# A change to a kernel

A Trainium2 kernel in raw Bass. Each change is traced through the code before it is run; then its result is given, and at the end why.

## The inputs

From the reference program:

~~~python
D_MODEL = 1024
BATCH = 1
SEQ = 128
DEPTH = 1
DEC_BATCH = 1
DEC_SEQ = 1024
PAST_LEN = 128
GRID_W = 64
GLA_HEADS = 4
GLA_KEY = D_MODEL // 2
GLA_VAL = D_MODEL
GLA_DK = GLA_KEY // GLA_HEADS
GLA_DV = GLA_VAL // GLA_HEADS
GATE_RANK = 16
GLA_TAU = 16.0
GLA_CHUNK = 64
S5_WIDTH = D_MODEL
S5_GROUP = 16
S5_GROUPS = S5_WIDTH // S5_GROUP
S5_STATE = 64
S5_CHUNK = 128
LRU_WIDTH = 3 * D_MODEL // 2
LRU_BLOCK = 128
LRU_BLOCKS = LRU_WIDTH // LRU_BLOCK
LRU_CONV = 4
LRU_C = 8.0
MLP_HIDDEN = 4 * D_MODEL
ALPHA = (2.0 * DEPTH) ** 0.25
BETA = (8.0 * DEPTH) ** -0.25
IN_WIDTHS = (GLA_KEY, GLA_KEY, GLA_VAL, GLA_VAL, 2 * GATE_RANK, S5_WIDTH, LRU_WIDTH, LRU_WIDTH, 3 * D_MODEL)
IN_COLS = sum(IN_WIDTHS)
kernel_name = "hybrid_gla_s5_rglru_flow_step"
F32 = jnp.float32
~~~

The reference program's inputs, by name, type and shape:

~~~text
x_prompt: float32 [1, 128, 1024]
x_sample: float32 [1, 1024, 1024]
state_gla: float32 [1, 1, 2, 4, 128, 256]
state_s5_re: float32 [1, 1, 2, 64, 64]
state_s5_im: float32 [1, 1, 2, 64, 64]
state_lru: float32 [1, 1, 2, 1536]
c: float32 [1, 1024]
c_ctx: float32 [1024]
w_ada: float32 [1, 1024, 6144]
b_ada: float32 [1, 6144]
w_in: float32 [1, 1024, 10272]
gla_w_gate: float32 [1, 2, 16, 512]
gla_b_gate: float32 [1, 2, 512]
gla_norm_g: float32 [1, 1024]
s5_lam_re: float32 [1, 2, 64, 64]
s5_lam_im: float32 [1, 2, 64, 64]
s5_log_step: float32 [1, 2, 64]
s5_b_re: float32 [1, 64, 64, 16]
s5_b_im: float32 [1, 64, 64, 16]
s5_c_re: float32 [1, 64, 16, 64]
s5_c_im: float32 [1, 64, 16, 64]
s5_d: float32 [1, 1024]
s5_w_glu: float32 [1, 1024, 1024]
lru_conv_w: float32 [1, 4, 1536]
lru_conv_b: float32 [1, 1536]
lru_w_a: float32 [1, 2, 12, 128, 128]
lru_b_a: float32 [1, 2, 1536]
lru_w_i: float32 [1, 2, 12, 128, 128]
lru_b_i: float32 [1, 2, 1536]
lru_lam: float32 [1, 2, 1536]
w_br_gla: float32 [1, 1024, 1024]
w_br_s5: float32 [1, 1024, 1024]
w_br_lru: float32 [1, 1536, 1024]
w_out: float32 [1, 1024, 1024]
ln1_g: float32 [1, 1024]
ln1_b: float32 [1, 1024]
ln2_g: float32 [1, 1024]
ln2_b: float32 [1, 1024]
w_mlp_in: float32 [1, 1024, 4096]
w_mlp_out: float32 [1, 4096, 1024]
~~~

## The kernel

This version passes the check below. Parts that the changes do not touch are left out, as marked.

~~~python
from contextlib import ExitStack
import numpy as np
import concourse.bass as bass
from concourse import mybir
F32 = mybir.dt.float32
F32R = mybir.dt.float32r
I32 = mybir.dt.int32
ALU = mybir.AluOpType
ACT = mybir.ActivationFunctionType
P = 128
D = 1024
KD = D // P
TC = 128
TS = 1024
T = TC + TS
NB = 3
# ... lines 17 to 21 left out
HEADS = 4
# ... lines 23 to 27 left out
NPAIR = T // P
# ... lines 29 to 31 left out
NMOD1 = 2 * KD
# ... lines 33 to 38 left out
GROUPS = 64
S5P = 64
S5I = 16
SCH = 8
NCH = T // SCH
NCC = TC // SCH
NCS = TS // SCH
# ... lines 46 to 48 left out
UW = 1024
PROJ0 = 7
AHEAD = 3
# ... lines 52 to 57 stand in the diff
(PC_W, PC_B, PC_BA, PC_BI, PC_C, PC_H0, PC_NEG, PC_NEG2) = (0, 4, 5, 7, 9, 11, 13, 15)
NPC = 17
class Chain:
    def __init__(self, eng, sem, i=0, per=0):
        self.eng, self.sem, self.base, self.per, self.n = eng, sem, i * per, per, 0
# ... lines 63 to 65 left out
    def sync(self):
        self.eng.wait_ge(self.sem, self.base + self.n)
# ... lines 68 to 80 left out
class Early:
    COLS = 4 * T + HEADS * DK + 4 * HEADS + NPAIR + T // 2 + 2 * UW
    def __init__(self, nc, ctx):
        def sb(name, shape, dt=F32):
            return ctx.enter_context(nc.sbuf_tensor(name, shape, dt))
# ... lines 86 to 91 left out
        self.hi, self.lo = sb("gla_hi", [P, UW], F32R), sb("gla_lo", [P, UW], F32R)
class Core:
    def __init__(self, nc, ctx, dram):
        self.nc, self.ctx, self.dram = nc, ctx, dram
        self.zero = ctx.enter_context(nc.sbuf_tensor("zero", [P, 1], F32))[:, 0:1]
        self.psum = ctx.enter_context(nc.psum_tensor("bank", [P, 8 * 512], F32))
        self.bank = [self.psum[:, i * 512:(i + 1) * 512] for i in range(8)]
        self.stage, self.sems = 1, []
# ... lines 100 to 105 stand in the diff
    def end_stage(self):
        self.nc.clear_and_free_semaphores(self.sems)
        self.nc.all_engine_barrier()
        self.stage, self.sems = self.stage + 1, []
def low_parts(pool, lo, raw, hi):
    for x in range(0, UW, UW // 4):
        part = slice(x, x + UW // 4)
        ins = pool.tensor_tensor(lo[:, part], raw[:, part], hi[:, part].bitcast(F32), ALU.subtract)
    return ins
class Stream:
    def __init__(self, core, name):
        self.core = core
        self.raw, self.hi, self.lo = [r[:] for r in core.raw], core.hi, core.lo
        self.raw_in = [core.sem(f"{name}_raw_in{s}") for s in range(2)]
        self.hi_done = core.sem(f"{name}_hi_done")
        self.split_done = core.sem(f"{name}_split_done")
        self.proj_done = core.sem(f"{name}_proj_done")
        self.bank_free = [core.sem(f"{name}_bank_free{s}") for s in range(2)]
    def prime(self, sync):
        sync.sem_inc(self.split_done, 2)
# ... lines 126 to 128 left out
    def load(self, sync, u, par, src, width=UW):
        sync.wait_ge(self.split_done, u + 1)
        sync.dma_start(self.raw[par][:, 0:width], src).then_inc(self.raw_in[par], 16)
    def split(self, pool, u, par, q, groups_before, width=UW, used=None):
        pool.wait_ge(self.raw_in[par], 16 * q + 16)
# ... lines 134 to 138 left out
        pool.tensor_tensor(self.hi[par][:, w], self.raw[par][:, w], self.core.zero.to_broadcast([P, width]),
                           ALU.add).then_inc(self.hi_done, 1)
        pool.wait_ge(self.hi_done, u + 1)
        pool.tensor_tensor(self.lo[par][:, w], self.raw[par][:, w], self.hi[par][:, w].bitcast(F32),
                           ALU.subtract).then_inc(self.split_done, 1)
    def split_hi(self, act, u, par, q, used):
        act.wait_ge(self.raw_in[par], 16 * q + 16)
        if used is not None:
            act.wait_ge(used[0], used[1])
        act.activation(self.hi[par][:], self.raw[par], ACT.Copy).then_inc(self.hi_done, 1)
    def split_lo(self, pool, u, par):
        pool.wait_ge(self.hi_done, u + 1)
        low_parts(pool, self.lo[par], self.raw[par], self.hi[par]).then_inc(self.split_done, 1)
    def project(self, pe, u, par, q, rhi, rlo, set_=None, nk=KD, k0=0, wait_split=True, start=True, stop=True,
                free=None):
        set_ = par if set_ is None else set_
        if wait_split:
            pe.wait_ge(self.split_done, u + 3)
        for b in range(NB):
            if start:
                sem, base = free or (self.bank_free[set_], 3 * q)
                pe.wait_ge(sem, base + b + 1)
# ... lines 161 to 168 left out
def modulate_and_lru(core, hhi, hlo, mod, lctx, gctx):
    nc, dram = core.nc, core.dram
    with ExitStack() as ctx:
        ctx.callback(core.end_stage)
        def sb(name, shape, dt=F32):
            return ctx.enter_context(nc.sbuf_tensor(name, shape, dt))
        def sem(name):
            return core.sem(name)
        NSR, NSC = 4, 5
        S = Stream(core, "lru")
        with ExitStack() as early:
            def tmp_sb(name, shape):
                return early.enter_context(nc.sbuf_tensor(name, shape, F32))
# ... lines 182 to 184 left out
            crow = tmp_sb("crow", [P, 2, D])
# ... lines 186 to 199 left out
        at = [sb(f"at{d}", [P, T]) for d in range(2)]
# ... lines 201 to 210 left out
        bada = sb("bada", [P, NMOD1])
# ... lines 212 to 225 left out
        cvec_in, small_in, crow_in, silu_done, row_used, col_used, pos_done, h_done, hi_done, lo_done = (
            sem(n) for n in ("cvec_in", "small_in", "crow_in", "silu_done", "row_used", "col_used", "pos_done", "h_done", "hi_done",
# ... lines 228 to 237 left out
        with nc.Block() as block:
            @block.sync
            def _(sync):
                sync.sem_inc(S.split_done, 2)
# ... lines 242 to 264 left out
                def store_y(i):
                    sync.wait_ge(y_done, i + 1)
                    sync.dma_start(dram["y_lru"][i + 1], y[:]).then_inc(y_out, 16)
                sync.dma_start(csilu[:], dram["cvec"]).then_inc(cvec_in, 16)
                load_col(0)
                sync.dma_start(crow[:].rearrange("p c d -> p (c d)"),
                               dram["crow"].rearrange("c d -> (c d)").partition_broadcast(P)).then_inc(crow_in, 16)
# ... lines 272 to 276 left out
                sync.dma_start(bada[:], dram["bada"][:, 0:NMOD1]).then_inc(small_in, 16)
# ... lines 278 to 310 left out
                sync.dma_start(dram["new_lru"], fin[:]).then_inc(fin_out, 16)
                sync.wait_ge(fin_out, 16)
                sync.wait_ge(y_out, 16 * LBLK)
                sync.wait_ge(S.split_done, 2 + NEXT + AHEAD_UNITS)
# ... lines 315 to 318 left out
            def _(pool):
# ... lines 320 to 333 left out
                pool.wait_ge(S.hi_done, NEXT + 4)
                low_parts(pool, pre.lo, S.raw[1], pre.hi).then_inc(S.split_done, 1)
                pool.wait_ge(S.hi_done, NEXT + 5)
                low_parts(pool, S.lo[1], S.raw[0], S.hi[1]).then_inc(S.split_done, 1)
            @block.tensor
            def _(pe):
                def band(u, b, out):
                    cols = slice(b * BW, (b + 1) * BW)
                    if b == 0:
                        pe.wait_ge(S.split_done, u + 3)
# ... lines 344 to 409 left out
            def _(act):
# ... lines 411 to 417 left out
                def gates_hi(i):
                    if i < LBLK:
# ... lines 420 to 422 left out
                        act.activation(lw_hi[:], lw_raw[:], ACT.Copy).then_inc(lw_hi_done, 1)
# ... lines 424 to 442 left out
                def high_part(i):
# ... lines 444 to 447 left out
                    act.activation(xc_hi[:, TC:T], xc[i % 2][:, XCS:XCS + TS], ACT.Copy).then_inc(xh_done, 1)
                def sigmoids(i, first, count):
                    for g in range(first, first + count):
# ... lines 451 to 454 left out
                        dst = rt[d] if q % 2 == 0 else it[d]
# ... lines 456 to 477 left out
                act.wait_ge(crow_in, 16)
                act.activation(crow[:], crow[:], ACT.Silu).then_inc(silu_done, 1)
                unit_hi(0)
                for n in range(NB * KD):
                    b, k = divmod(n, KD)
                    act.wait_ge(h_done, n + 1)
                    act.activation(hhi[:, k, b * BW:(b + 1) * BW], h[n % 4][:], ACT.Copy).then_inc(hi_done, 1)
# ... lines 485 to 545 left out
            def _(dve):
# ... lines 547 to 611 left out
                def modulation():
# ... lines 613 to 632 left out
                    for n in range(NB * KD + 1):
                        if n < NB * KD:
# ... lines 635 to 637 left out
                            lo, hi = b * BW, (b + 1) * BW
# ... lines 639 to 678 left out
def gla(core, hhi, hlo, pre, lam):
    nc, dram = core.nc, core.dram
    with ExitStack() as ctx:
        ctx.callback(core.end_stage)
        def sb(name, shape, dt=F32):
            return ctx.enter_context(nc.sbuf_tensor(name, shape, dt))
        def sem(name):
            return core.sem(name)
        S = Stream(core, "gla")
# ... lines 688 to 721 left out
        y_out = [sem(f"y_out{b}") for b in range(NB)]
# ... lines 723 to 726 left out
        LAST = HEADS - 1
# ... lines 728 to 732 left out
        UNITS = [("glr", 0, 0), ("q", 0, 0), ("k", 0, 0), ("v", 0, 0), ("v", 0, 1)]
# ... lines 734 to 837 left out
        with nc.Block() as block:
# ... lines 839 to 910 left out
            def _(pe):
# ... lines 912 to 1004 left out
                pe.wait_ge(S.split_done, u0 + 3)
# ... lines 1006 to 1018 left out
            def _(act):
                st = Chain(act, act_s)
                def unit_hi(u):
                    act.wait_ge(S.raw_in[u % 2], 16 * (u // 2) + 16)
                    if u in USED:
                        act.wait_ge(USED[u][1], USED[u][2])
                    act.activation(whi[SLOT[u]][:], S.raw[u % 2], ACT.Copy).then_inc(S.hi_done, 1)
                def evac_band(n):
# ... lines 1027 to 1040 left out
                    elif h == LAST:
                        act.wait_ge(o_mm, NSTEP * LAST + NPAIR)
# ... lines 1043 to 1124 left out
            def _(dve):
# ... lines 1126 to 1175 left out
                def collect(h, s):
                    d, n = STEPS[s]
                    dve.wait_ge(o_mm, NSTEP * h + s + 1)
                    if d == 0 and n % NB == 0 and h >= 2:
                        dve.wait_ge(y_out[n // NB], 32 * (h - 1))
# ... lines 1181 to 1186 left out
                def advance(h, s):
# ... lines 1188 to 1193 left out
                    dst = end_state(s)
                    if n == 0:
# ... lines 1196 to 1201 left out
                        at = NPAIR - 1 if d else 1
# ... lines 1203 to 1299 left out
G4 = 4
NBT = GROUPS // G4
LAGS = SCH + 1
KW = SCH * S5I
def s5_and_gates(core, hhi, hlo, lam):
    nc, dram = core.nc, core.dram
    with ExitStack() as ctx:
        ctx.callback(core.end_stage)
        def sb(name, shape, dt=F32):
            return ctx.enter_context(nc.sbuf_tensor(name, shape, dt))
        def sem(name):
            return core.sem(name)
        H1, H2 = slice(0, S5P), slice(S5P, P)
        UNITS_U, UNITS_G = KD, 3 * KD
        UNITS = UNITS_U + UNITS_G
# ... lines 1315 to 1317 left out
        LAST = NBT
        RESET = (NCC, NCS)
        S = Stream(core, "s5")
        S.raw, S.hi, S.lo = S.raw[::-1], S.hi[::-1], S.lo[::-1]
# ... lines 1322 to 1328 left out
        fins = sb("s5_fins", [P, 2, GROUPS])
# ... lines 1330 to 1333 left out
        with ExitStack() as early:
            def tmp_sb(name, shape):
                return early.enter_context(nc.sbuf_tensor(name, shape, F32))
# ... lines 1337 to 1373 left out
        yb = [sb(f"yb{s}", [P, G4, NCH]) for s in range(2)]
        kst = [sb(f"kst{s}", [32, G4, KW]) for s in range(2)]
        v = sb("s5v", [P, 2, G4, NCH])
        (p_in, act_p, trig, dve_s, pw_done, pq_done, bb_done, lag_mm, lag_done, lag_out, tab_done, tab_in0, tab_in1,
         band_done, band_free, item_done, item_free, w_done, w_free, wt_done, ca_done, pool_s, coef_done, bblk_done,
         scan_done, rot_done, fin_s, hn_done, kd_out, y_out0, y_out1, fin_out, const_done) = (
            sem(n) for n in (
                "p_in", "act_p", "trig", "dve_s", "pw_done", "pq_done", "bb_done", "lag_mm", "lag_done", "lag_out",
                "tab_done", "tab_in0", "tab_in1", "band_done", "band_free", "item_done", "item_free", "w_done", "w_free",
                "wt_done", "ca_done", "pool_s", "coef_done", "bblk_done", "scan_done", "rot_done", "fin_s", "hn_done",
                "kd_out", "y_out0", "y_out1", "fin_out", "const_done"))
        blk_clear = sem("blk_clear")
        tab_out = [sem(f"tab_out{s}") for s in range(2)]
        ub_in = [sem(f"ub_in{s}") for s in range(3)]
        wia_in = [sem(f"wia_in{s}") for s in range(2)]
# ... lines 1389 to 1394 stand in the diff
            return bank[:, :, 0:2 * NCH].rearrange("p b (g c) -> p b g c", c=NCH)
        def two(ap):
            return ap.rearrange("p (b g) c -> p b g c", b=2)
        def v3(ap, a):
            return ap.rearrange("p (g a i) -> p g a i", g=G4, a=a)
        def bands(n, slot):
            per = [4 if k < 14 else 3 for k in range(LAST)] + [0]
            per[LAST] = NB * UNITS_G - LEAD - sum(per)
            first = BANDS_U + LEAD + sum(per[:n])
            cut = [first, first + 1, first + 2, first + 3, first + per[n]] if n < LAST else [first + per[n]] * 5
# ... lines 1405 to 1410 stand in the diff
            if n + 1 < NBT:
                T_ITEM.append(count)
                count += 2
            if n < NBT:
                K_ITEM.append(count)
                count += 1
            if n:
                Y_ITEM.append(count)
                count += 2
        with nc.Block() as block:
            @block.sync
            def _(sync):
                S.prime(sync)
                sync.sem_inc(S.split_done, 2)
                sync.sem_inc(S.hi_done, 2)
                for par in range(2):
                    sync.sem_inc(S.raw_in[par], 16)
                sync.sem_inc(band_done, 3 + U_AHEAD)
# ... lines 1429 to 1448 left out
                def store_tab(q):
                    sync.wait_ge(tab_done, q + 1)
                    dst = dram["s5_tab"][4 * q:4 * q + 4].rearrange("b p x g c -> p x b (g c)")
                    src = tabq[q % 2][:].rearrange("p x (b g) c -> p x b (g c)", b=4)
                    for x in range(2):
                        sync.dma_start(dst[:, x], src[:, x]).then_inc(tab_out[q % 2], 16)
# ... lines 1455 to 1480 left out
                sync.wait_ge(lag_out, 16)
                sync.sem_inc(const_done, 1)
# ... lines 1483 to 1491 stand in the diff
                        load_u(n + 1)
                        if n >= 1:
                            sync.wait_ge(rot_done, n)
                        load_tab(n + 1)
                    if n < NBT:
                        sync.wait_ge(item_free, K_ITEM[n] + 1)
                        kd = dram["kd"][n * G4:(n + 1) * G4].rearrange("g j d i -> j g (d i)")
                        ks = kst[n % 2]
                        sync.dma_start(kd[:, :, SCH * S5I:(2 * SCH - 1) * S5I],
                                       ks[0:S5I, :, 0:(SCH - 1) * S5I]).then_inc(kd_out, 16)
                        sync.dma_start(kd[:, :, 0:(SCH - 1) * S5I],
# ... lines 1503 to 1512 stand in the diff
                            sync.wait_ge(item_done, Y_ITEM[n - 2] + 1 + 1)
# ... lines 1514 to 1524 stand in the diff
                st = Chain(pool, pool_s)
                def input_weights(n):
                    gs = slice(n * G4, (n + 1) * G4)
# ... lines 1528 to 1532 left out
                    w4 = [v3(wt[c][:], SCH) for c in range(2)]
                    x4 = v3(wtmp[:], SCH)
                    wsb = [pww[c][:, gs, :].unsqueeze(3).to_broadcast([P, G4, SCH, S5I]) for c in range(2)]
                    bbb = [bb[c][:, gs, :].unsqueeze(2).to_broadcast([P, G4, SCH, S5I]) for c in range(2)]
# ... lines 1537 to 1554 left out
                for n in range(LAST + 1):
                    if n == 0:
                        input_weights(1)
                    splits(bands(n, 0))
                    splits(bands(n, 1))
                    if n + 2 < NBT:
# ... lines 1561 to 1566 stand in the diff
                    u, b = divmod(n, NB)
                    par = u % 2
                    if b == 0:
                        pe.wait_ge(S.split_done, u + 3)
# ... lines 1571 to 1574 left out
                    for k in range(KD):
                        w = slice(k * P, (k + 1) * P)
                        for x, (wts, r) in enumerate(((S.hi, hhi), (S.hi, hlo), (S.lo, hhi))):
                            mm = pe.matmul(out, wts[par][:, w], r[:, k, cols],
                                           start=(k == 0 and x == 0), stop=(k == KD - 1 and x == 2))
                    mm.then_inc(band_done, 1)
                def item(k):
                    if k >= 2:
                        pe.wait_ge(item_free, k - 1)
# ... lines 1584 to 1592 left out
                def inputs(n):
                    pe.wait_ge(item_free, T_ITEM[n] + 1 + 1)
# ... lines 1595 to 1665 left out
            def _(act):
# ... lines 1667 to 1677 left out
                def input_powers(c):
                    act.activation(pww[c][H1, :, ::-1], pw[c][H1, 0:SCH, :].rearrange("p l g -> p g l"), ACT.Copy)
                    act.activation(pww[c][H2], pw[c][H2, 0:SCH, :].rearrange("p l g -> p g l"), ACT.Copy).then_inc(pq_done, 1)
                def output_powers(c):
                    act.activation(pq[c][H1], pw[c][H1].rearrange("p l g -> p g l"), ACT.Copy)
                    act.activation(pq[c][H2, :, 0:1], pw[c][H2, 0:1, :].rearrange("p l g -> p g l"), ACT.Copy)
                    act.activation(pq[c][H2, :, SCH:0:-1], pw[c][H2, 1:LAGS, :].rearrange("p l g -> p g l"),
                                   ACT.Copy).then_inc(pq_done, 1)
                def evac_u(n):
# ... lines 1687 to 1689 left out
                    act.wait_ge(band_done, 3 + n + 1)
                    nb = BW // SCH
                    act.activation(up[u % 2][:, :, b * nb:(b + 1) * nb],
                                   core.bank[U_BANK[n] if n < U_AHEAD else n % 2][:, 0:BW].rearrange("p (c s) -> p s c", s=SCH),
                                   ACT.Copy).then_inc(band_free, 1)
                    ahead(n)
                def evac_gate(n):
# ... lines 1697 to 1704 left out
                    act.wait_ge(band_done, 3 + n + 1)
# ... lines 1706 to 1711 left out
                def evac_t(n):
                    for x in range(2):
                        k = T_ITEM[n] + x
                        act.wait_ge(item_done, k + 1)
                        act.activation(win[:, 4 * x:4 * x + 4, :], core.bank[2 + k % 2][:, :].rearrange("p (a m) -> p a m", a=4),
                                       ACT.Copy).then_inc(item_free, 1)
                def evac_k(n):
# ... lines 1719 to 1724 left out
                    act.activation(kst[n % 2][:], core.bank[2 + k % 2][0:2 * S5I, :].rearrange("p (g a) -> p g a", a=KW),
                                   ACT.Copy).then_inc(item_free, 1)
                def resets(n):
# ... lines 1728 to 1730 left out
                    act.activation(fins[H1, :, gs], h[H1, :, :, 1 + RESET[0]], ACT.Copy).then_inc(fin_s, 1)
                    act.activation(fins[H2, :, gs], h[H2, :, :, 0], ACT.Copy).then_inc(fin_s, 1)
                    act.wait_ge(fin_s, 2 * n + 2)
                    act.activation(h[H1, :, :, 1 + RESET[0]], init[H1, :, gs], ACT.Copy).then_inc(hn_done, 1)
                    act.activation(h[H2, :, :, NCH], init[H2, :, gs], ACT.Copy).then_inc(hn_done, 1)
                def evac_y(n):
                    if n >= 2:
                        act.wait_ge(y_out[n % 2], 128 * (n // 2))
                    for x in range(2):
                        k = Y_ITEM[n] + x
                        act.wait_ge(item_done, k + 1)
                        act.activation(yb[n % 2][:, 2 * x:2 * x + 2, :],
                                       core.bank[2 + k % 2][:, 0:2 * NCH].rearrange("p (g c) -> p g c", c=NCH),
                                       ACT.Gelu_apprx_tanh).then_inc(item_free, 1)
# ... lines 1745 to 1776 left out
                for n in range(LAST + 1):
                    for b in bands(n, 0):
                        evac_gate(b)
                    if n + 1 < NBT:
# ... lines 1781 to 1785 left out
                    if n < NBT:
                        evac_k(n)
                        if n + 1 < NBT:
                            b_blocks(n + 1)
                    for b in bands(n, 2):
# ... lines 1791 to 1800 stand in the diff
                TT, TS_, STT = dve.tensor_tensor, dve.tensor_scalar, dve.scalar_tensor_tensor
                M, A_, SB = ALU.mult, ALU.add, ALU.subtract
                re, im = lam[:, 0, :], lam[:, 1, :]
# ... lines 1804 to 1918 left out
                for q in range(4):
# ... lines 1920 to 1925 left out
                    for k in range(8):
                        n = 2 ** k
                        cnt = min(n, NCH - n)
                        dst = tq[:, :, :, n:n + cnt]
# ... lines 1930 to 1949 left out
                def output_weights(n):
                    gs = slice(n * G4, (n + 1) * G4)
                    if n >= 2:
                        dve.wait_ge(item_done, Y_ITEM[n - 2] + 1 + 1)
# ... lines 1954 to 1964 left out
                def states(n):
# ... lines 1966 to 1987 left out
                    if n >= 2:
                        dve.wait_ge(item_done, Y_ITEM[n - 2] + 1 + 1)
# ... lines 1990 to 2003 left out
def merge_and_mlp(core, mod, x1):
    nc, dram = core.nc, core.dram
    with ExitStack() as ctx:
        ctx.callback(core.end_stage)
        def sb(name, shape, dt=F32):
            return ctx.enter_context(nc.sbuf_tensor(name, shape, dt))
        def sem(name):
            return core.sem(name)
# ... lines 2012 to 2014 left out
                 [4, 5, 6, 7, 8, 9, 10, 11], list(range(8))]
        USED = [0, 64, 160, 224, 288]
# ... lines 2017 to 2022 stand in the diff
        yin = [yin_mem[:, s * T:(s + 1) * T] for s in range(4)]
        scr = sb("mrg_scr", [P, 3 * D])
        crow, wrow = scr[:, 0:2 * D], scr[:, 2 * D:3 * D]
        junk = core.psum[:, 6 * 512:8 * 512]
        NLATE = 6 * KD - NMOD1
        dot, bada = sb("mrg_dot", [P, NLATE, 2]), sb("mrg_bada", [P, NLATE])
        crow_in, crow_silu, row_in, row_used, bada_in = (
            sem(n) for n in ("crow_in", "crow_silu", "row_in", "row_used", "bada_in"))
# ... lines 2031 to 2034 left out
        pos_in = sem("pos_in")
        gt = [sb(f"gt{s}", [P, T]) for s in range(2)]
# ... lines 2037 to 2042 stand in the diff
        mt = [yin_mem[:, (KD + n) * BW:(KD + n + 1) * BW] for n in range(2)]
        qs, sd = (yin_mem[:, (KD + 2 + n) * BW:(KD + 3 + n) * BW] for n in range(2))
# ... lines 2045 to 2074 left out
        at = U0
# ... lines 2076 to 2118 left out
        loads = []
        for ph, name, off in ((LRU, "y_lru", 1), (GLA_, "y_gla", 2), (S5_, "y_s5", 0)):
            for k, slot in enumerate(ORDER[ph]):
                tile = slot if ph == LRU else k
                loads.append((name, tile + off, slot))
# ... lines 2124 to 2128 left out
        def turned(tile):
            return tile[:].rearrange("p (t c) -> p c t", t=SCH)
        def issue(act, n):
# ... lines 2132 to 2137 stand in the diff
                f = n + 8
                if 1 <= n < 4:
                    act.wait_ge(filled, f)
                    issue(act, n + 3)
# ... lines 2142 to 2151 stand in the diff
            act.activation(dst, src, ACT.Copy).then_inc(hi_f, 1)
# ... lines 2153 to 2159 stand in the diff
                lo, hi = (x.rearrange("p (c t) -> p c t", t=SCH) for x in (lo, hi))
            dve.tensor_tensor(lo, src, hi, ALU.subtract).then_inc(filled, 1)
        with nc.Block() as block:
            @block.sync
# ... lines 2164 to 2170 stand in the diff
                    sync.wait_ge(S.bank_free[par], 3 * q + 3)
                    sync.dma_start(gt[par][:], dram[src][bass.ds(idx, 1)].rearrange("a p n -> (a p) n")).then_inc(gt_in[par], 16)
                def lru_units(m):
                    w = dram["w_br_lru"][bass.ds(m, 1)].rearrange("a p n -> (a p) n")
                    S.load(sync, UNIT[LRU] + 2 * m, 0, w[:, 0:UW])
                    S.load(sync, UNIT[LRU] + 2 * m + 1, 1, w[:, UW:UW + 4 * P], 4 * P)
# ... lines 2177 to 2182 left out
                for s in range(2):
                    sync.wait_ge(y_out[s], 16 * (KD // 2))
# ... lines 2185 to 2204 left out
                def load_x(m):
                    sync.wait_ge(filled, FILL[OUT] + m + 1)
                    sync.dma_start(x1[:, m, :], dram["x_t"][m]).then_inc(x_in[m], 16)
# ... lines 2208 to 2229 left out
                def store_y(b, k0, k1):
                    sync.dma_start(dram["y"].rearrange("k p t -> p k t")[:, k0:k1, band_cols(b)],
                                   x1[:, k0:k1, band_cols(b)]).then_inc(y_stored, 16)
# ... lines 2233 to 2242 left out
                sync.wait_ge(y_stored, 32 * NB + 16)
            @block.gpsimd
            def _(pool):
# ... lines 2246 to 2252 stand in the diff
                    for j in range(2):
                        before = USED[LRU] + 24 * i + 12 * j
                        split(UNIT[LRU] + 4 * i + 2 * j, 0, 4 + 2 * i + j, before - 4)
                        split(UNIT[LRU] + 4 * i + 2 * j + 1, 1, 4 + 2 * i + j, before, 4 * P)
                for ph in (GLA_, S5_):
                    with pool.Fori(0, 4) as i:
# ... lines 2259 to 2263 left out
                for u in range(U0, END):
                    pool.wait_ge(S.hi_done, u + 1)
                    pool.tensor_tensor(WLO[SLOT[u]], S.raw[u % 2], WHI[SLOT[u]].bitcast(F32),
                                       ALU.subtract).then_inc(S.split_done, 1)
# ... lines 2268 to 2281 left out
            def _(pe):
                def tile_product(ph, i, j):
                    order = ORDER[ph]
                    pe.wait_ge(S.bank_free[j], 12 * ph + 3 * i + 3)
                    for k, slot in enumerate(order):
# ... lines 2287 to 2290 left out
                        if kk == 0:
                            pe.wait_ge(S.split_done, u + 3)
                        pe.wait_ge(filled, FILL[ph] + k + 1)
# ... lines 2294 to 2306 left out
                def ready(n):
                    kind, i, x, b, u = VISITS[n]
                    if u not in seen:
                        seen.add(u)
                        pe.wait_ge(S.split_done, u + 3)
# ... lines 2312 to 2316 left out
                def products(n, ks, first, last, w0, rhi, rlo):
                    kind, i, x, b, u = VISITS[n]
                    out = core.bank[n % 6][:, 0:BW]
                    for k in ks:
                        if kind == "mix" and n < 2:
                            pe.wait_ge(filled, FILL[OUT] + k + 1)
# ... lines 2323 to 2370 left out
                    if b and m == 7:
                        variance(NB + b - 1)
                mean(2 * NB - 1, NB - 1)
# ... lines 2374 to 2396 stand in the diff
                    else:
                        act.wait_ge(y_out[m % 2], 16 * (m // 2))
                    act.wait_ge(used, USED0 + USED[GLU] + 8 * (m + 1))
# ... lines 2400 to 2402 left out
                    if m < 4:
                        fill_act(act, m)
                    if m == 4:
                        act.wait_ge(filled, KD + 4)
                        issue(act, 7)
# ... lines 2408 to 2410 left out
                    act.wait_ge(glu_done, m + 1)
                    act.dma_start(dram["y_s5"][m], gt[m % 2][:]).then_inc(y_out[m % 2], 16)
# ... lines 2413 to 2416 left out
                def unit_hi(u):
                    act.wait_ge(S.raw_in[u % 2], 16 * (u // 2) + 16)
# ... lines 2419 to 2424 left out
                    act.activation(WHI[SLOT[u]], S.raw[u % 2], ACT.Copy).then_inc(S.hi_done, 1)
# ... lines 2426 to 2439 left out
                def evac_in(n):
# ... lines 2441 to 2449 left out
                    act.activation(yhi[:, KD + j, band_cols(b)], r, ACT.Square).then_inc(ahi_done, 1)
                    units_after(n)
                def square(q, b):
# ... lines 2453 to 2456 left out
                    for half in range(2):
                        ks = slice(half * KD // 2, (half + 1) * KD // 2)
                        act.wait_ge(cent_done, 2 * q + half + 1)
                        act.activation(sq[:, ks, :], x1[:, ks, band_cols(b)], ACT.Square).then_inc(sq_done, 1)
# ... lines 2461 to 2468 left out
                def high(b, ks):
# ... lines 2470 to 2475 left out
                    for k in ks:
                        act.wait_ge(t_done, KD * b + k + 1)
                        act.activation(yhi[:, k, band_cols(b)], sq[:, k, :], ACT.Copy).then_inc(h_hi, 1)
# ... lines 2479 to 2495 left out
                act.wait_ge(filled, FILL[OUT])
# ... lines 2497 to 2543 left out
                for k in range(KD - 2):
                    final(NB - 1, k)
            @block.vector
# ... lines 2547 to 2563 stand in the diff
                for n in range(8, 12):
                    fill_dve(dve, n)
                def dots(a):
# ... lines 2567 to 2569 left out
                    for c in range(2):
                        dve.scalar_tensor_tensor(junk, wrow, 1.0, crow[:, c * D:(c + 1) * D], ALU.mult, ALU.mult,
                                                 accum_out=dot[:, a, c:c + 1]).then_inc(row_used, 1)
                        dve.wait_ge(row_used, 2 * a + c + 1)
                def modulation():
                    dve.wait_ge(bada_in, 16)
                    st(dve.tensor_tensor(mod[:, NMOD1:6 * KD, :], dot[:], bada[:].unsqueeze(2).to_broadcast([P, NLATE, 2]), ALU.add))
# ... lines 2577 to 2585 left out
                def gated(ph, m):
# ... lines 2587 to 2590 left out
                    for b in range(NB):
                        cols = slice(b * BW, (b + 1) * BW)
                        bk, dst, g = core.bank[3 * par + b][:, 0:BW], x1[:, m, cols], gt[par][:, cols]
# ... lines 2594 to 2596 left out
                        else:
                            st(dve.tensor_tensor(g, bk, g, ALU.mult))
                            dve.tensor_tensor(dst, dst, g, ALU.add).then_inc(S.bank_free[par], 1)
# ... lines 2600 to 2762 left out
                for k in range(KD - 2, KD):
                    dve.wait_ge(xh_done, KD * (2 * NB - 1) + k + 1)
                    xk = x1[:, k, band_cols(NB - 1)]
                    dve.tensor_scalar(xk, xk, lnp[:, 2, k:k + 1], lnp[:, 3, k:k + 1], ALU.mult, ALU.add).then_inc(last_done, 1)
def build(nc, dram):
# ... lines 2768 to 2773 stand in the diff
            core.weight_buffers(hctx)
            with ExitStack() as lctx:
                with ExitStack() as gctx:
                    pre, lam = modulate_and_lru(core, hhi, hlo, mod, lctx, gctx)
                    gla(core, hhi, hlo, pre, lam)
                s5_and_gates(core, hhi, hlo, lam)
        x1 = ctx.enter_context(nc.sbuf_tensor("x1", [P, KD, T], F32))
        core.weight_buffers(ctx)
        merge_and_mlp(core, mod, x1)
def units(w, tiles):
    k, m = w.shape
    return np.ascontiguousarray(w.reshape(k // P, P, m // P, P).transpose(2, 1, 0, 3)).reshape(m // P, P, k)[tiles]
def tables():
    quarter = D // 4
    omega = 1.0 / (np.float32(10000.0) ** (np.arange(quarter, dtype=np.float32) / np.float32(quarter)))
# ... lines 2789 to 2796 left out
def layout(a):
# ... lines 2798 to 2800 left out
    part = [w_in[:, cols[n]:cols[n + 1]] for n in range(9)]
# ... lines 2802 to 2848 left out
    st = np.stack([f["state_s5_re"][0, 0], f["state_s5_im"][0, 0]])
# ... lines 2850 to 2874 left out
    arrays, dram = {}, {}
    for name, a in layout(inputs).items():
        arrays[f"in_{name}"] = a
        dram[name] = nc.dram_tensor(f"in_{name}", a.shape, mybir.dt.from_np(a.dtype), kind="ExternalInput").ap()
    for name, shape in SCRATCH.items():
        dram[name] = nc.dram_tensor(f"mid_{name}", shape, F32, kind="Internal").ap()
    for name, shape in OUTPUTS.items():
        dram[name] = nc.dram_tensor(f"out_{name}", shape, F32, kind="ExternalOutput").ap()
# ... lines 2883 to 2889 left out
~~~

## The check

Each version is built for the chip and then run in the instruction-level simulator with its race detector on. The run must end, and the outputs must be finite and agree with the reference within bounds. A version can fail by a data race, a semaphore race, a deadlock, NaN or inf, wrong values, a read of memory that it has not written, or a refusal by the build. The simulator fills memory that was never written with NaN and refuses most reads of bytes that still belong to an earlier tile.

## Change 1, to the kernel above

~~~diff
--- before.py
+++ after.py
@@ -52,6 +52,7 @@
 AHEAD_BANK = (0, 1, 5, 6, 7, 2, 3, 4, 0)
 GATE_BANK = (0, 1, 5)
 AHEAD_UNITS = 5
+Y_HEAD = 4
 U_AHEAD = 3
 U_BANK = (0, 1, 2)
 PAD_SLACK = 32
@@ -100,6 +101,13 @@
     def weight_buffers(self, ctx):
         self.raw, self.hi, self.lo = ([ctx.enter_context(self.nc.sbuf_tensor(f"w{self.stage}_{part}{s}", [P, UW], dt)) for s in range(2)]
                                       for part, dt in (("raw", F32), ("hi", F32R), ("lo", F32R)))
+    def glu_buffers(self):
+        at = self.nc.alloc_sbuf_tensor_at
+        w0 = self.x1_base + KD * T * 4
+        y_tiles = at("x1_head", [P, Y_HEAD, T], F32, offset=self.x1_base)
+        raw, hi, lo = ([at(f"glu_{part}{s}", [P, UW], dt, offset=w0 + (2 * n + s) * UW * 4)[:] for s in range(2)]
+                       for n, (part, dt) in enumerate((("raw", F32), ("hi", F32R), ("lo", F32R))))
+        return y_tiles, raw, hi, lo
     def sem(self, name):
         self.sems.append(self.nc.alloc_semaphore(name=f"stage{self.stage}_{name}"))
         return self.sems[-1]
@@ -1389,6 +1397,10 @@
         u_st = [sem(f"u_st{s}") for s in range(2)]
         gate_out = [sem(f"s5_gate_out{s}") for s in range(2)]
         tab_in, y_out = [tab_in0, tab_in1], [y_out0, y_out1]
+        glu_in, glu_hi, glu_lo = [sem(f"glu_in{s}") for s in range(2)], sem("glu_hi"), sem("glu_lo")
+        y_head = sem("y_head")
+        y_landed = core.y_landed = nc.alloc_semaphore(name="y_landed")
+        y_tiles, glu_raw, glu_whi, glu_wlo = core.glu_buffers()
         bank_r = core.psum[:, 4 * 512:6 * 512].rearrange("p (b x) -> p b x", b=2)
         bank_i = core.psum[:, 6 * 512:8 * 512].rearrange("p (b x) -> p b x", b=2)
         def w_view(bank):
@@ -1405,6 +1417,10 @@
             if n == LAST:
                 cut[0] = first
             return range(cut[slot], cut[slot + 1])
+        def store_out(queue, m, ts, landed):
+            for t in ts:
+                dst = dram["y_d"][m * G4 * S5I:(m + 1) * G4 * S5I].rearrange("(g i) t c -> i g t c", i=S5I)[:, :, t, :]
+                queue.dma_start(dst, yb[m % 2][t * S5I:(t + 1) * S5I]).then_inc(landed, 16)
         T_ITEM, K_ITEM, Y_ITEM = [0], [], []
         count = 2
         for n in range(LAST + 1):
@@ -1483,9 +1499,22 @@
                 def units_from(n):
                     first = [b for s in range(4) for b in bands(n, s)]
                     return [b // NB + 2 for b in first if b % NB == 0 and b // NB + 2 < UNITS]
+                def load_ahead():
+                    sync.wait_ge(band_done, 3 + NB * UNITS)
+                    for u in range(2):
+                        sync.dma_start(glu_raw[u], dram["w_glu"][u]).then_inc(glu_in[u], 16)
+                    for s in range(2):
+                        sync.wait_ge(y_out[s], 128 * (Y_HEAD * P // (G4 * S5I) // 2))
+                    for k in range(Y_HEAD):
+                        src = dram["y_d"][k * P:(k + 1) * P].rearrange("p t c -> p (t c)")
+                        sync.dma_start(y_tiles[:, k, :], src).then_inc(y_head, 16)
+                    sync.wait_ge(fin_s, 2 * NBT)
+                    sync.dma_start(dram["new_s5"], fins[:]).then_inc(fin_out, 16)
                 for n in range(LAST + 1):
                     for u in units_from(n):
                         load_unit(u)
+                    if n == LAST:
+                        load_ahead()
                     if n + 1 < NBT:
                         if n >= 2:
                             sync.wait_ge(item_done, Y_ITEM[n - 2] + 1 + 1)
@@ -1503,10 +1532,10 @@
                                        ks[S5I:2 * S5I, :, S5I:SCH * S5I]).then_inc(kd_out, 16)
                     if n:
                         sync.wait_ge(item_free, Y_ITEM[n - 1] + 1 + 1)
-                        m = n - 1
-                        for t in range(SCH):
-                            dst = dram["y_d"][m * G4 * S5I:(m + 1) * G4 * S5I].rearrange("(g i) t c -> i g t c", i=S5I)[:, :, t, :]
-                            sync.dma_start(dst, yb[m % 2][t * S5I:(t + 1) * S5I]).then_inc(y_out[m % 2], 16)
+                        if n < LAST:
+                            store_out(sync, n - 1, range(SCH), y_out[(n - 1) % 2])
+                        else:
+                            store_out(sync, n - 1, range(SCH // 2), y_landed)
                     if n < NBT:
                         sync.wait_ge(kd_out, 32 * n + 32)
                         if n >= 2:
@@ -1514,11 +1543,10 @@
                         for s in range(SCH):
                             d0 = (SCH - 1 - s) * S5I
                             sync.dma_start(wias[n % 2][s * S5I:(s + 1) * S5I], kd[:, :, d0:d0 + P]).then_inc(wia_in[n % 2], 16)
-                sync.wait_ge(fin_s, 2 * NBT)
-                sync.dma_start(dram["new_s5"], fins[:]).then_inc(fin_out, 16)
                 sync.wait_ge(fin_out, 16)
+                sync.wait_ge(y_head, 16 * Y_HEAD)
                 for s in range(2):
-                    sync.wait_ge(y_out[s], 128 * (NBT // 2))
+                    sync.wait_ge(y_out[s], 128 * (NBT // 2 - s))
                     sync.wait_ge(gate_out[s], 16 * (UNITS_G // 2))
             @block.gpsimd
             def _(pool):
@@ -1561,6 +1589,10 @@
                         input_weights(n + 2)
                     splits(bands(n, 2))
                     splits(bands(n, 3))
+                for u in range(2):
+                    pool.wait_ge(glu_hi, u + 1)
+                    low_parts(pool, glu_wlo[u], glu_raw[u], glu_whi[u]).then_inc(glu_lo, 1)
+                pool.wait_ge(glu_lo, 2)
             @block.tensor
             def _(pe):
                 def band(n):
@@ -1791,10 +1823,16 @@
                         evac_gate(b)
                     if n + 1 < NBT:
                         decay(n + 1)
+                    if n == LAST:
+                        for u in range(2):
+                            act.wait_ge(glu_in[u], 16)
+                            act.activation(glu_whi[u], glu_raw[u], ACT.Copy).then_inc(glu_hi, 1)
                     if n:
                         evac_y(n - 1)
                     for b in bands(n, 3):
                         evac_gate(b)
+                act.wait_ge(item_free, Y_ITEM[NBT - 1] + 1 + 1)
+                store_out(act, NBT - 1, range(SCH // 2, SCH), y_landed)
             @block.vector
             def _(dve):
                 st = Chain(dve, dve_s)
@@ -2017,6 +2055,7 @@
         FILL = [0, 8, 20, 28, 36]
         UNIT = [0, 8, 24, 32, 40]
         S = Stream(core, "mrg")
+        core.sems.append(core.y_landed)
         yhi = sb("yhi", [P, LBLK, T], F32R)
         ylo = sb("ylo", [P, LBLK, T], F32R)
         yin_mem = sb("yin", [P, 4 * T])
@@ -2037,6 +2076,7 @@
         (used, filled, hi_f, glu_done, dve_s, merged_done) = (
             sem(n) for n in ("used", "filled", "hi_f", "glu_done", "dve_s", "merged_done"))
         yin_in = [sem(f"yin_in{s}") for s in range(4)]
+        y_in = [sem(f"y_in{k}") for k in range(Y_HEAD, KD)]
         y_out = [sem(f"y_out{s}") for s in range(2)]
         gt_in = [sem(f"gt_in{s}") for s in range(2)]
         sq = yin_mem[:, 0:KD * BW].rearrange("p (k t) -> p k t", k=KD)
@@ -2132,6 +2172,8 @@
             if n < len(loads):
                 name, tile, _ = loads[n]
                 act.dma_start(yin[n % 4][:], dram[name][tile]).then_inc(yin_in[n % 4], 16)
+        def tile_in(n):
+            return turned(yin[n % 4]) if loads[n][0] == "y_s5" else yin[n % 4][:]
         def fill_act(act, n, src=None, slot=None, f=None):
             if src is None:
                 _, _, slot = loads[n]
@@ -2142,10 +2184,10 @@
                 elif n >= 6:
                     act.wait_ge(filled, f - 1)
                     issue(act, n + 2)
-                act.wait_ge(yin_in[n % 4], 16 * (KD // 4 + n // 4 + 1))
+                act.wait_ge(yin_in[n % 4], 16 * (n // 4 + 1))
                 if free_at[n] is not None:
                     act.wait_ge(used, free_at[n])
-                src = yin[n % 4][:]
+                src = tile_in(n)
             dst = yhi[:, slot, :]
             if len(src.shape) == 3:
                 dst = dst.rearrange("p (c t) -> p c t", t=SCH)
@@ -2153,7 +2195,7 @@
         def fill_dve(dve, n, src=None, slot=None, f=None):
             if src is None:
                 _, _, slot = loads[n]
-                f, src = n + 8, yin[n % 4][:]
+                f, src = n + 8, tile_in(n)
             dve.wait_ge(hi_f, f + 1)
             lo, hi = ylo[:, slot, :], yhi[:, slot, :].bitcast(F32)
             if len(src.shape) == 3:
@@ -2164,7 +2206,15 @@
             def _(sync):
                 S.prime(sync)
                 sync.sem_inc(used, USED0)
-                with sync.Fori(0, 4) as i:
+                sync.sem_inc(S.split_done, 2)
+                sync.sem_inc(S.hi_done, 2)
+                for par in range(2):
+                    sync.sem_inc(S.raw_in[par], 16)
+                for k in range(Y_HEAD, KD):
+                    if k == KD - 1:
+                        sync.wait_ge(core.y_landed, 128)
+                    sync.dma_start(x1[:, k, :], dram["y_d"][k * P:(k + 1) * P].rearrange("p t c -> p (t c)")).then_inc(y_in[k - Y_HEAD], 16)
+                with sync.Fori(1, 4) as i:
                     for j in range(2):
                         S.load(sync, 2 * i + j, j, dram["w_glu"][bass.ds(2 * i + j, 1)].rearrange("a p n -> (a p) n"))
                 def tile_of(src, idx, q, par):
@@ -2246,7 +2296,7 @@
                 pool.memset(eps[:], LN_EPS).then_inc(const_done, 1)
                 def split(u, par, q, used_at, width=UW):
                     S.split(pool, u, par, q, None, width, (used, used_at + USED0))
-                with pool.Fori(0, 4) as i:
+                with pool.Fori(1, 4) as i:
                     for j in range(2):
                         split(2 * i + j, j, i, 16 * i + 8 * j - 8)
                 with pool.Fori(0, 4) as i:
@@ -2374,23 +2424,18 @@
                 variance(2 * NB - 1)
             @block.scalar
             def _(act):
-                def issue_s5(k):
-                    act.dma_start(yin[k % 4][:], dram["y_d"][k * P:(k + 1) * P].rearrange("p t c -> p (t c)")).then_inc(yin_in[k % 4], 16)
-                for k in range(4):
-                    issue_s5(k)
-                act.dma_start(crow, dram["crow"].rearrange("c d -> (c d)").partition_broadcast(P)).then_inc(crow_in, 16)
-                act.dma_start(bada[:], dram["bada"][:, NMOD1:6 * KD]).then_inc(bada_in, 16)
                 for k in range(KD):
-                    if k >= 2 and k + 2 < KD:
-                        act.wait_ge(filled, k - 1)
-                        issue_s5(k + 2)
-                    act.wait_ge(yin_in[k % 4], 16 * (k // 4 + 1))
-                    fill_act(act, None, turned(yin[k % 4]), k, k)
+                    if k >= Y_HEAD:
+                        act.wait_ge(y_in[k - Y_HEAD], 16)
+                    fill_act(act, None, x1[:, k, :], k, k)
+                    if k == 1:
+                        act.dma_start(crow, dram["crow"].rearrange("c d -> (c d)").partition_broadcast(P)).then_inc(crow_in, 16)
+                        act.dma_start(bada[:], dram["bada"][:, NMOD1:6 * KD]).then_inc(bada_in, 16)
+                    if k == 3:
+                        for n in range(4):
+                            issue(act, n)
                 act.wait_ge(crow_in, 16)
                 act.activation(crow, crow, ACT.Silu).then_inc(crow_silu, 1)
-                for n in range(4):
-                    act.wait_ge(filled, n + 5)
-                    issue(act, n)
                 for m in range(KD):
                     if m < 2:
                         act.wait_ge(filled, KD)
@@ -2547,17 +2592,16 @@
             def _(dve):
                 st = Chain(dve, dve_s)
                 for k in range(KD):
-                    dve.wait_ge(yin_in[k % 4], 16 * (k // 4 + 1))
-                    fill_dve(dve, None, turned(yin[k % 4]), k, k)
+                    if k >= Y_HEAD:
+                        dve.wait_ge(y_in[k - Y_HEAD], 16)
+                    fill_dve(dve, None, x1[:, k, :], k, k)
                 for m in range(KD):
                     if m == KD - 1:
                         for n in range(4, 8):
                             fill_dve(dve, n)
                     dve.wait_ge(S.bank_free[m % 2], 3 * (m // 2) + 6)
                     gm = gt[m % 2][:]
-                    tmp = x1[:, m % 2, :]
-                    st(dve.tensor_tensor(tmp, yhi[:, m, :].bitcast(F32), ylo[:, m, :].bitcast(F32), ALU.add))
-                    dve.tensor_tensor(gm, gm, tmp, ALU.mult).then_inc(glu_done, 1)
+                    dve.tensor_tensor(gm, gm, x1[:, m, :], ALU.mult).then_inc(glu_done, 1)
                     dve.wait_ge(glu_done, m + 1)
                     if m < 4:
                         fill_dve(dve, m)
@@ -2768,6 +2812,7 @@
     with ExitStack() as ctx:
         core = Core(nc, ctx, dram)
         mod = ctx.enter_context(nc.sbuf_tensor("mod", [P, 6 * KD, 2], F32))
+        core.x1_base = nc.sbuf_base
         with ExitStack() as hctx:
             hhi = hctx.enter_context(nc.sbuf_tensor("hhi", [P, KD, T], F32R))
             hlo = hctx.enter_context(nc.sbuf_tensor("hlo", [P, KD, T], F32R))
~~~

### Trace

1. Hunks in order.
   - `Y_HEAD = 4`.
   - `glu_buffers` lays `x1_head` and six weight tiles over fixed addresses.
   - s5 gains `glu_in`, `glu_hi`, `glu_lo`, `y_head` and the stage-crossing `y_landed`, plus `store_out`.
   - s5 sync gains `load_ahead`; the last y store is split between sync and act, and the closing waits change.
   - Pool and act split GLU units 0 and 1 early.
   - Merge adds `y_landed` to `core.sems`, plus `y_in` and `tile_in`. The `yin_in` counts drop by `KD // 4`.
   - Merge sync primes semaphores and loads x1 tiles 4..7; GLU loops start at 1.
   - Act and DVE fill from x1, and the GLU product reads x1.
   - `build` records `x1_base`.

2. Addresses. `x1_base` is taken after `mod`, just before `hhi`. `hhi` and `hlo` take 8·1152·4 = 36864 bytes each. After `hctx` closes, `x1` is the next allocation, so it should take the place of `hhi`. `weight_buffers` then puts raw0, raw1, hi0, hi1, lo0, lo1 at +36864 in 4096-byte steps. `w0 + (2 * n + s) * UW * 4` gives the same six addresses, ending at 61440, inside the old `hlo`. `x1_head` ends at 18432, inside `hhi`. Dtypes match as well. The builder's alignment is not visible, but both allocations start from the same base.

3. Are `hhi` and `hlo` dead when overwritten? `load_ahead` opens with `band_done >= 3 + NB * UNITS`. The semaphore starts at `3 + U_AHEAD`, standing for three zero bands and the U bands projected earlier, so this is the count after the final band. PE has read everything by then. Both the weight loads and the head loads follow that wait.

4. Can that wait deadlock? It runs at n = 16, after the units for that pass. `bands` at LAST puts everything in slot 0, because `cut[0] = first`. Act evacuates slot 0 before it waits on `glu_in`. `fin_s >= 32` comes from act's resets, and only the `new_s5` store and sync's half of the m = 15 store stand behind it on sync. `evac_y(15)` needs `y_out[1] >= 128*7`, from stores m = 1..13 already issued. No cycle appears in the printed lines.

5. Does `y_out[s] >= 512` prove m = 0..7 landed? Each m adds 128, four per parity. Could m = 8 supply some of it? `evac_y(8)` first waits for `y_out[0] >= 128 * 4`, and store 8 follows its `item_free`. So 512 is passed only after the first four. Parity 1 is the same with m = 9. Rows 0..511 are tiles 0..3.

6. Early split: act waits for `glu_in[u]`, pool for `glu_hi`, and pool's last wait is `glu_lo >= 2`. Units 0 and 1 are complete before the barrier. The copy and subtraction use SBUF operands and the F32R types already used by `split_hi`.

7. Closing counts: `128 * (NBT // 2 - s)` is 1024 for m = 0, 2..14 and 896 for m = 1..13. The m = 15 store is eight DMAs, t = 0..3 on sync and t = 4..7 on act, each adding 16: 128 on `y_landed`. Merge waits for 128 before tile 7 (rows 896..1023, m = 14 and 15). Tile 6 needs m = 12 and 13, already waited for. `y_landed` is absent from s5's clear list and is cleared after merge.

8. Source of the late store: may merge overwrite `yb[1]` while those eight DMAs still read it? No s5 wait covers them, and an engine barrier is not a DMA completion; the Trainium skill's DMA page gives the completion semaphore as the ordering available. Until `y_in[3]`, merge writes x1 4..6, yhi 0..6, ylo 0..6, crow, bada and the first yin tiles.
   - Relative to x1_base, yhi starts at 61440 and ylo at 116736.
   - s5's own tensors start beyond 73728 + 24576 = 98304, which is exactly yhi slot 8.
   - If `yb[1]` falls in yhi slots 8..11 or ylo slots 7..11, the writers follow the landing.
   - If it falls in ylo 0..6, or under yin or crow, nothing orders them.
   - The declarations before `yb` are left out, so its address cannot be formed. This stays open.

9. Merge priming: `split_done` is 2 + 2 = 4, so PE's `u + 3` passes for units 0 and 1 and waits for unit 2. Load of unit 2 needs 3. `raw_in` primed at 16 makes pool's first wait 32, reached by that load; `hi_done` at 2 makes its wait 3. Sync primes before it issues the load, so pool's increments cannot stand in for the priming. `used_at = 8` at i = 1, j = 0 protects hi[0].

10. Fill ordering: tiles 0..3 were awaited through `y_head >= 64` before the barrier. Tiles 4..7 each have a `y_in`, waited for by both act and DVE. DVE also waits for `hi_f`.

11. Layout: y_d rows are (t c). The old fill turned them; the new 2-D source does not, so yhi, ylo, the GLU banks and gt are all in (t c) order. `gm * x1[:, m, :]` multiplies equal orders, and y_s5 is stored that way. Later `tile_in` turns only `y_s5` loads, and `fill_act` and `fill_dve` rearrange the destination for a 3-D source. The order is restored there. x1 holds the original y, which replaces hi + lo.

12. x1 reuse: `gated` writes x1[:, m] later on DVE, after the GLU products and the eight y fills from x1 on that engine. PE reads yhi and ylo, not x1. Removing the `st(...)` also removes its increment, but `Chain` counts its own calls.

13. yin ring: `issue` 0..3 uses fresh slots. The removed `filled, n + 5` waits guarded y_d data in yin, which is no longer there. Slot counts are now 16·(n//4 + 1), one load per four. At n = 1, `filled >= 9` means load 0 is consumed before load 4 reuses slot 0. The crow wait is kept.

14. Weighing: counts, layout and aliases close. The riskiest access is the m = 15 store reading `yb[1]` across the stage end. `sync.wait_ge(core.y_landed, 128)` and the `y_in` wait at k = 7 order only what follows them. A race is possible, but no printed address establishes an overlap. The forecast is a pass, with a data race as the main alternative.

Verdict before the run: it passes the check (chance of passing: 63 in 100).

### Result

The version read memory that it had not written, or went out of bounds.

~~~text
RuntimeError: Attempt to read data for sbuf tensor x1 (id: 196) accessed memory that's potentially conflicting with
  - x1_head_9696 (line 107, 
~~~

## Trying a fix

The message, cut after `line 107,`, refuses a read of `x1` (id 196) because `x1_head_9696` conflicts with it. `load_ahead` writes tiles 0..3 through `y_tiles`, the tensor `x1_head`. `build` then makes another tensor, `x1`, at that address, and merge reads `x1[:, k, :]` for k below 4 without writing it. Equal addresses do not transfer ownership of bytes; the `y_tiles` line of `glu_buffers` set this off. The six `glu_` weights repeat the slip: units 0 and 1 are written through them, while merge reads `core.hi` and `core.lo` from new tensors. A repair has to give writer and reader one tensor. Creating all seven in `glu_buffers` and handing them to merge covers every reader, including those in left-out lines. The stack allocations stay only to reserve space.

~~~diff
--- before.py
+++ after.py
@@ -105,8 +105,9 @@
         at = self.nc.alloc_sbuf_tensor_at
         w0 = self.x1_base + KD * T * 4
-        y_tiles = at("x1_head", [P, Y_HEAD, T], F32, offset=self.x1_base)
-        raw, hi, lo = ([at(f"glu_{part}{s}", [P, UW], dt, offset=w0 + (2 * n + s) * UW * 4)[:] for s in range(2)]
-                       for n, (part, dt) in enumerate((("raw", F32), ("hi", F32R), ("lo", F32R))))
-        return y_tiles, raw, hi, lo
+        self.x1 = at("x1", [P, KD, T], F32, offset=self.x1_base)
+        self.late = [[at(f"glu_{part}{s}", [P, UW], dt, offset=w0 + (2 * n + s) * UW * 4) for s in range(2)]
+                     for n, (part, dt) in enumerate((("raw", F32), ("hi", F32R), ("lo", F32R)))]
+        raw, hi, lo = ([w[:] for w in part] for part in self.late)
+        return self.x1, raw, hi, lo
     def sem(self, name):
         self.sems.append(self.nc.alloc_semaphore(name=f"stage{self.stage}_{name}"))
@@ -2823,7 +2824,8 @@
                     gla(core, hhi, hlo, pre, lam)
                 s5_and_gates(core, hhi, hlo, lam)
-        x1 = ctx.enter_context(nc.sbuf_tensor("x1", [P, KD, T], F32))
+        ctx.enter_context(nc.sbuf_tensor("x1_room", [P, KD, T], F32))
         core.weight_buffers(ctx)
-        merge_and_mlp(core, mod, x1)
+        core.raw, core.hi, core.lo = core.late
+        merge_and_mlp(core, mod, core.x1)
 def units(w, tiles):
     k, m = w.shape
~~~

Tiles 0..3 and GLU units 0 and 1 are now written and read through the same tensors, so the refusal should go. The full `x1` ends at 36864 and the weights at 61440, still inside the 73728 bytes of `hhi` and `hlo`, and the space total is unchanged. The reservations must remain harmless when unused. Step 8's open question about `yb[1]` is untouched and could now show as a race. A pass is the likelier outcome. Chance of passing: 72 in 100.

The patched version passed the check.

The run confirms that one tensor for writer and reader ends the refusal; the sharing of the weights was not tested alone, nor was the patch run on a chip. Transfers, addresses and waits are as before, so it only quiets the check and gives up no overlap. "The six `glu_` weights repeat the slip" is too wide: merge reloads raw before reading it.

## Why change 1 failed

The check's own text decides: most reads of bytes that still belong to an earlier tile are refused. Before the change, merge itself wrote what it read there.

On a chip this read should be harmless (not run). Base and stride agree, and `sync.wait_ge(y_head, 16 * Y_HEAD)` waits for all 64 before the barrier. The Trainium skill's DMA page says the full count means the data has landed.

The trace in hindsight. Step 2 went wrong. It computed that `x1` "should take the place of `hhi`", and took equal addresses as enough. Step 10 then accepted tiles 0..3 because they "were awaited through `y_head >= 64`", without asking under which name they were written, and step 14 said "aliases close". The printed declarations and the check's sentence about an earlier tile's bytes were enough to show it.

Step 8's list of early merge writes omits `pool.memset(eps[:], LN_EPS)`. The late `yb[1]` store it left open stands unchanged in the patched version, which ran under the race detector without a report; that is no proof for a chip.

To carry over. When a change writes data early for a later stage to read, check that the later read uses the same tensor object as the write; equal addresses and a correct wait do not satisfy this simulator's ownership rule.
